# A change to a kernel

A Trainium2 kernel in raw Bass. Each change is traced through the code before it is run; then its result is given, and at the end why.

## The inputs

From the reference program:

~~~python
D_MODEL = 1024
BATCH = 1
SEQ = 256
DEPTH = 2
N_MEM = 256
HEAD_DIM = 64
MIX_WIDTH = D_MODEL
MEM_HEADS = 4
MEM_WIDTH = MEM_HEADS * HEAD_DIM
MAIN_WIDTH = MIX_WIDTH - MEM_WIDTH
SB_HEADS = MAIN_WIDTH // HEAD_DIM
CONV_WIDTH = 3
D_FF = -(-8 * D_MODEL // (3 * 256)) * 256
N_A_LAYERS = DEPTH // 2
N_B_LAYERS = DEPTH - N_A_LAYERS
BLOCK_Q = 128
EPS = 1e-6
CHUNK = 64
N_META = 16
Q_BLOCK = 128
N_MIXERS = 3
NEG_INF = -1e30
REL_BUCKETS = 32
REL_MAX_DIST = 128
REL_HEADS = 16
D_FF_2 = 2816
A_HEADS = 8
A_HD = 64
A_VD = 2 * A_HD
B_HEADS = 16
B_Q_RANK = 256
B_KV_RANK = 256
B_VD = 64
IDX_HEADS = 8
IDX_DIM = 64
TOPK_MAX = 256
C_Q_HEADS = 16
C_KV_HEADS = 2
C_GROUP = C_Q_HEADS // C_KV_HEADS
C_HD = 64
WINDOW = 128
WINDOW_CHUNKS = -(-WINDOW // CHUNK)
C_BEHIND = WINDOW_CHUNKS * CHUNK
_drawn_inputs = setup_inputs
def setup_inputs(seed=0):
    out = dict(first_inputs(seed))
    for name, value in second_inputs(seed + 1).items():
        if name != "x":
            out[name + "_2"] = value
    return out
def setup_inputs(seed=0):
    import zlib
    import numpy as np
    out = dict(_drawn_inputs(seed))
    spreads = {}
    factors = {'kv_norm': 2.742, 'mem_norm': 5.979, 'b_q_norm_2': 8.0}
    for name, (base, spread) in spreads.items():
        noise = np.random.default_rng([zlib.crc32(name.encode()), seed]).standard_normal(out[name].shape)
        drawn = base * np.exp(spread * noise) if base else spread * noise
        out[name] = __import__('jax').numpy.asarray(drawn.astype(out[name].dtype))
    for name, factor in factors.items():
        out[name] = (out[name] * factor).astype(out[name].dtype)
    return out
~~~

## The kernel

This version passes the check below. Parts that the changes do not touch are left out, as marked.

~~~python
from contextlib import ExitStack
import numpy as np
import concourse.bass as bass
from concourse import mybir
F32 = mybir.dt.float32
F32R = mybir.dt.float32r
ACT = mybir.ActivationFunctionType
ALU = mybir.AluOpType
AX = mybir.AxisListType
P = 128
D = 1024
KT = D // P
SEQ = 256
META = 16
TOK = META + SEQ
REAL = slice(META, TOK)
ALL = slice(0, TOK)
F = 2816
FT = F // P
HD = 64
MAIN = 768
MT = MAIN // P
MEM = 256
EPS = 1e-6
HEADS = 16
# ... lines 26 to 33 left out
LOG = KEYS_A + TOK + META
# ... lines 35 to 41 left out
G_MIX, G_KV, G_MEM, G_FFN, G_FINAL, G_FFN1, G_LNMIX, G_FFN2 = 0, 16, 24, 32, 48, 56, 72, 88
G_FIRST = G_FFN
G_CONV, G_LATENT, G_BQ = 104, 122, 126
class Stage:
    def __init__(self, name, count, dmas, size):
        self.name, self.count, self.dmas, self.size, self.first = name, count, dmas, size, None
# ... lines 48 to 51 left out
        for st in stages:
# ... lines 53 to 72 left out
def two_blocks(nc, A, out):
    st, chunks = plan()
    ctx = ExitStack()
    def sb(name, shape, dt=F32, where=ctx):
# ... lines 77 to 79 left out
    with ctx:
# ... lines 81 to 86 left out
        rstd, lnv, ssq, sq = sb("rstd", [P, TOK]), sb("lnv", [P, TOK]), sb("ssq", [P, TOK]), sb("sq", [P, 2, TOK])
        ident, ones, halves, tri = (sb(n, [P, P]) for n in ("ident", "ones", "halves", "tri"))
        eps, gains, small = sb("eps", [P, 1]), sb("gains", [P, P]), sb("small", [P, 4])
        lamb, lprod = sb("lamb", [P, 4, HD]), sb("lprod", [P, 2, HD])
        dots, edots, lam = sb("dots", [P, 2]), sb("edots", [P, 2]), sb("lam", [P, 1])
        vis = sb("vis", [P, LOGB])
        with ExitStack() as one:
# ... lines 94 to 99 left out
            with ExitStack() as ph:
                xin, memin = sb("xin", [P, 2, D], F32, ph), sb("memin", [P, 2, D], F32, ph)
                metain = sb("metain", [META, D], F32, ph)
                vecs, vecs2 = sb("vecs", [P, P], F32, ph), sb("vecs2", [4, P], F32, ph)
# ... lines 104 to 111 left out
        bias = sb("bias", [P, HEADS, LOG])
# ... lines 113 to 140 left out
        bank = ctx.enter_context(nc.psum_tensor("bank", [P, 8, 512], F32))
# ... lines 142 to 144 left out
        head_ready, rest_ready = sem("head_ready"), sem("rest_ready")
        weights_used, drained = sem("weights_used"), sem("drained")
        parts, parts_read = sem("parts"), sem("parts_read")
        x_in, mem_in, meta_in, vec_first, vec_in = (sem(n) for n in ("x_in", "mem_in", "meta_in", "vec_first", "vec_in"))
# ... lines 149 to 151 left out
        vecs_turned, gains_ready, meta_turned = sem("vecs_turned"), sem("gains_ready"), sem("meta_turned")
        turned, x_set = sem("turned"), sem("x_set")
        lam_dots, lam_exp, lam_ready = sem("lam_dots"), sem("lam_exp"), sem("lam_ready")
        sq_ready, ssq_ready, xg_hi_ready, xg_ready = sem("sq_ready"), sem("ssq_ready"), sem("xg_hi_ready"), sem("xg_ready")
        stats_done, ln_done, rstd_ready = sem("stats_done"), sem("ln_done"), sem("rstd_ready")
# ... lines 157 to 175 left out
        xg = (xg_hi, xg_lo)
        prep_cols = [slice(0, MEM)] + [REAL] * 5 + [ALL] * 5 + [REAL]
# ... lines 178 to 182 left out
        PREPS = len(prep_cols)
        xg_first = [KT * sum(bool(t) for t in prep_targets[:e]) for e in range(PREPS + 1)]
        def width(c):
            return c.stop - c.start
        def tile(t, d, c):
            if isinstance(d, int):
                return t[:, d, c]
            return t[:, bass.ds(d, 1), c].rearrange("p a t -> p (a t)")
        def column(t, d):
            return t[:, d:d + 1] if isinstance(d, int) else t[:, bass.ds(d, 1)]
        def across(ap, n):
            return ap.unsqueeze(1).broadcast_to([ap.shape[0], n, ap.shape[1]])
        def landed_at(stage, i, s):
            return chunks.landed[stage.first + s] + 16 * stage.dmas * i
# ... lines 197 to 202 stand in the diff
                self.prep = feeds - 1
                self.hi, self.lo, self.gate, self.up, self.act_cols = hi, lo, gate, up, act_cols
                self.ups, self.downs = st[f"up{n}"], st[f"down{n}"]
                self.acts = FT * n
        one_mem = (act1_hi, act1_lo, gate1, up1, slice(0, SEQ))
        two_mem = (act2_hi, act2_lo, gate2, up2, ALL)
        last_mem = (act2_hi, act2_lo, gate2, up2, slice(0, SEQ))
        ffns = [FeedForward(0, REAL, 3, 1.0, *one_mem), FeedForward(1, REAL, 5, 1.0, *one_mem),
                FeedForward(2, ALL, 7, 0.5, *two_mem), FeedForward(3, ALL, 9, 0.5, *two_mem),
                FeedForward(4, ALL, 10, 0.5, *two_mem), FeedForward(5, REAL, 12, 0.5, *last_mem)]
        order_one = [6, 7, 0, 1, 2, 3, 4, 5]
        outs = [(st["wo0"], 2, REAL, order_one), (st["wo1"], 4, REAL, order_one),
# ... lines 215 to 220 left out
        def _(sp):
# ... lines 222 to 228 left out
            def free(stage, c):
                g = stage.first + c
                if not isinstance(g, int) or g >= 2:
                    sp.wait_ge(rest_ready, g - 1)
            def load(stage, c, s, *sources):
                slot = (stage.first + s) % 2
                free(stage, c)
                for q, src in enumerate(sources):
                    sp.dma_start(part(slot, q), src).then_inc(landed[slot], 16)
# ... lines 238 to 243 stand in the diff
                    load(outs[n][0], c, c % 2, pick(v, 2 * c), pick(v, 2 * c + 1))
            def feed_forward(f, gate, up, down):
                with sp.Fori(0, FT // 2) as i:
                    for s in range(2):
                        load(f.ups, 2 * i + s, s, pick(gate, 2 * i + s), pick(up, 2 * i + s))
                v = tiles(down)
                with sp.Fori(0, KT // 2) as i:
                    for s in range(2):
                        slot = (f.downs.first + s) % 2
# ... lines 253 to 258 stand in the diff
            mixer(st["conv"], (a_in, 0), (a_in, MT), (a_in, 2 * MT))
            out_projection(0, A["w_o"][0])
            feed_forward(ffns[0], tiles(A["w_gate"][0]), tiles(A["w_up"][0]), A["w_down"][0])
            mixer(st["mem1"], (mkv[1], 0), (mkv[1], 2), (b_in, MT))
            mixer(st["stick"], (b_in, 0), (wkv, 0), (wkv, MT))
            out_projection(1, A["w_o"][1])
            feed_forward(ffns[1], tiles(A["w_gate"][1]), tiles(A["w_up"][1]), A["w_down"][1])
            def second_ffn(n, wi, wo):
                feed_forward(ffns[n], tiles(wi, 0, F), tiles(wi, F, 2 * F), wo)
            second_ffn(2, A["ffn1_wi_2"][0], A["ffn1_wo_2"][0])
            aw = tiles(A["a_w_in_2"][0])
# ... lines 270 to 276 left out
            for q in range(2):
                sp.dma_start(part(slot, q), bw[:, :, q * P:(q + 1) * P]).then_inc(landed[slot], 16)
            sp.dma_start(part(slot, 2)[:, :, 0:8], bw[:, :, 576:584]).then_inc(landed[slot], 16)
            sp.dma_start(part(slot, 2)[:, :, 8:P], bw[:, :, 0:P - 8]).then_inc(landed[slot], 16)
            free(win, 1)
            for q in range(2):
                sp.dma_start(part(1 - slot, q), bw[:, :, 256 + q * P:256 + (q + 1) * P]).then_inc(landed[1 - slot], 16)
            for q in range(2):
                sp.dma_start(part(1 - slot, 2)[:, :, q * HD:(q + 1) * HD], bw[:, :, 512:576]).then_inc(landed[1 - slot], 16)
# ... lines 286 to 294 left out
            for t in range(2):
                sp.wait_ge(out_a, t + 1)
                sp.wait_ge(out_v, t + 1)
                sp.dma_start(out[0, t * P:(t + 1) * P, :], ot[:, t, :]).then_inc(stored, 16)
            sp.wait_ge(stored, 32)
        @block.gpsimd
        def _(gp):
# ... lines 302 to 320 left out
            def clear_ssq(e):
                if e:
                    gp.wait_ge(stats_done, e)
                settle(gp.memset(ssq[:, :], 0.0))
            def sum_squares(e, d, s):
# ... lines 326 to 329 left out
                gp.tensor_tensor(ssq[:, c], ssq[:, c], sq[:, s, c], ALU.add).then_inc(ssq_ready, 1)
# ... lines 331 to 340 left out
            gp.dma_start(rbT[:, :], A["rel_bias_2"].rearrange("b h -> h b"), allow_slow_non_contiguous=True).then_inc(rb_in, 16)
# ... lines 342 to 347 left out
            def feed_forward(f):
                with gp.Fori(0, FT // 2) as i:
                    for s in range(2):
                        c = 2 * i + s
                        gate, up = f.gate[:, s, f.act_cols], f.up[:, s, f.act_cols]
                        gp.wait_ge(silu_ready, f.acts + c + 1)
                        gp.wait_ge(drained, f.ups.first + c + 1)
                        gp.tensor_tensor(up, gate, up, ALU.mult).then_inc(act_full, 1)
# ... lines 356 to 362 left out
            gp.wait_ge(weights_used, st["mem1"].first)
# ... lines 364 to 368 left out
            gp.dma_start(skewed.rearrange("q h n -> h q n"), bass.AP(scratch.tensor, 0, [[SPAN, HEADS], [0, P], [1, SPAN]])).then_inc(rows_copied, 16)
            gp.wait_ge(y_ready, 2 * KT)
            gp.memset(bias[:, :, COL_M], 0.0).then_inc(bias_cleared, 1)
            gp.wait_ge(bias_cleared, 1)
            gp.wait_ge(rows_copied, 16)
            for col, q0, rows in ((COL_A, META, P), (COL_B, META + P, P), (COL_M, 0, META)):
                gp.dma_start(bias[0:rows, :, col], bass.AP(skewed.tensor, TOK - 1 - q0,
                             [[HEADS * SPAN - 1, rows], [SPAN, HEADS], [1, width(col)]])).then_inc(bias_in, 16)
# ... lines 377 to 380 left out
            gp.memset(bias[0:HD, :, KEYS_A + TOK - HD:KEYS_A + TOK], NEG).then_inc(bias_ready, 1)
# ... lines 382 to 386 left out
            gp.wait_ge(weights_used, st["win"].first + 1)
            for r in range(2):
                gp.dma_start(uv[:, r, :, :], A["b_w_uv_2"][0][:, r * P:(r + 1) * P, :].rearrange("h p n -> p h n")).then_inc(uv_in, 16)
# ... lines 390 to 401 left out
        def _(act):
# ... lines 403 to 407 left out
            def tables(name):
                act.preload_act_table_set(name)
            def split(stage, pair, s):
                g, slot = stage.first + 2 * pair + s, (stage.first + s) % 2
                act.wait_ge(landed[slot], landed_at(stage, pair, s))
                if not isinstance(g, int) or g >= 2:
                    act.wait_ge(weights_used, g - 1)
                act.activation(w_hi[slot][:, 0:stage.size], raw[slot][:, 0:stage.size], ACT.Copy).then_inc(head_ready, 1)
            def split_ahead(g):
                if g + 2 < len(chunks.at):
                    split(*place(g + 2))
            def prepare(e, d, s, src):
                n = KT * e + d
                if not isinstance(n, int) or n >= 2:
                    act.wait_ge(ssq_ready, n - 1)
                act.activation(sq[:, s, prep_cols[e]], src, ACT.Square).then_inc(sq_ready, 1)
                for t, (hi, _, gain, c) in enumerate(prep_targets[e]):
                    ins = act.activation(tile(hi, d, c), src, ACT.Copy, scale=column(gains, gain + d))
                    if t == len(prep_targets[e]) - 1:
# ... lines 427 to 467 stand in the diff
            act.activation(edots[:, :], dots[:, :], ACT.Exp).then_inc(lam_exp, 1)
            def values_turned(n):
                act.wait_ge(v_turned, n + 1)
                act.activation(vn[:, :, :], bank[:, 6, 0:2 * P].rearrange("p (a b) -> p a b", b=P), ACT.Copy).then_inc(v_ready, 1)
            def mem_chain(u):
                act.wait_ge(m_max, u + 1)
                for q in range(4):
                    ins = act.activation(pm[:, q, :], bank[:, 4 + q // 2, (q % 2) * MEM:(q % 2 + 1) * MEM], ACT.Exp,
                                         bias=nm1[:, q:q + 1], accum_out=sm1[:, q:q + 1])
                ins.then_inc(m_exp, 1)
                values_turned(attends("mem", u))
                act.wait_ge(m_turned, u + 1)
                act.activation(ptm[:, :, :], bank[:, 6:8, :], ACT.Copy).then_inc(m_pt, 1)
            def stick_chain(u):
# ... lines 482 to 484 left out
                act.activation(sl[:, :, :], sl[:, :, :], ACT.Ln, bias=ones[:, 0:1]).then_inc(s_log, 1)
# ... lines 486 to 488 left out
            def pair_end(n, d):
                act.wait_ge(o_done, n + 1)
                act.activation(y_hi[:, d, REAL], bank[:, 3, 0:SEQ], ACT.Copy).then_inc(y_hi_ready, 1)
            def first_mixers(layer):
                m = st[f"mem{layer}"]
                for c in range(2 + MT):
# ... lines 495 to 501 left out
                    else:
                        act.wait_ge(y_full, c - 1)
                        act.activation(y_hi[:, c - 2, REAL], cy[:, c % 2, :], ACT.Copy).then_inc(y_hi_ready, 1)
            def diff_mixer():
                first = st["diff"].first
                for i in range(10):
                    h, b = i - 1, i - 2
                    if 0 <= h < 8:
# ... lines 510 to 512 left out
                        act.activation(aln[:, :, :], aln[:, :, :], ACT.Exp, scale=-0.5).then_inc(a_rms, 1)
                    if b >= 0:
                        act.wait_ge(a_turned, b + 1)
                        act.activation(apt[:, :], bank[:, 3, 0:384], ACT.Copy)
                        act.activation(apt0[:, :], bank[0:META, 4, 0:TOK], ACT.Copy).then_inc(a_pt, 1)
                        act.wait_ge(a_o, b + 1)
                        act.activation(osq[:, :], bank[:, 5, 0:TOK], ACT.Square).then_inc(a_osq, 1)
                    if 0 <= h < 8:
                        act.wait_ge(a_vt, h + 1)
                        act.activation(avn[0:META, 0, :], bank[0:META, 4, 0:P], ACT.Copy)
                        act.activation(avn[:, 1:3, :], bank[:, 4, P:3 * P].rearrange("p (a b) -> p a b", b=P), ACT.Copy).then_inc(a_v, 1)
# ... lines 524 to 528 left out
                    if b >= 0:
                        act.wait_ge(a_osum, b + 1)
                        settle(act.activation(oln[:, :], bank[:, 3, 0:TOK], ACT.Ln, bias=eps[:, 0:1], scale=1.0 / P))
                        act.activation(oln[:, :], oln[:, :], ACT.Exp, scale=-0.5).then_inc(a_orms, 1)
                    if i < 8:
                        act.wait_ge(parts_read, 2 * mixer_order(st["diff"], i) + 2)
                        act.activation(asq[:, :, :], aqkv[:, i % 2, 0:2, :], ACT.Square).then_inc(a_sq, 1)
                    if b >= 0:
                        act.wait_ge(a_oy, b + 1)
                        act.activation(y_hi[:, b, :], oy[:, :], ACT.Copy).then_inc(y_hi_ready, 1)
            def index():
                win, uqi = st["win"].first, st["uqi"].first
                act.wait_ge(drained, win + 1)
# ... lines 542 to 545 left out
                act.activation(rcq[:, 0:SEQ], rcq[:, 0:SEQ], ACT.Exp, scale=-0.5).then_inc(i_rcq, 1)
                act.wait_ge(i_cq, 1)
                act.activation(cq_hi[:, :, :], cq[:, :, :], ACT.Copy).then_inc(i_cq_hi, 1)
                act.wait_ge(drained, win + 2)
# ... lines 550 to 555 left out
                act.activation(rck[:, :], rck[:, :], ACT.Exp, scale=-0.5).then_inc(i_rms, 1)
                split_ahead(win + 1)
                split_ahead(uqi)
                for h in range(8):
# ... lines 560 to 562 left out
                    act.activation(rel[:, h % 2, :], bank[:, (5, 6, 7, 0)[h % 4], 0:LOGB], ACT.Relu, scale=HD ** -0.5).then_inc(i_rel, 1)
                n = 0
                for t, keys in enumerate(KEY_TILES):
                    for half in range(2):
                        act.wait_ge(i_vb, n + 1)
                        k = width(keys)
                        act.activation(vb[0:k, t, half * 512:(half + 1) * 512], bank[0:k, 1 + half, :], ACT.Copy).then_inc(i_vb_out, 1)
                        n += 1
            def pick_mixer():
                index()
                first = st["uq"].first
                for i in range(10):
                    c, b = i - 1, i - 2
                    if 0 <= c < 8:
                        act.wait_ge(b_sums, c + 1)
                        settle(act.activation(lq[:, :], bank[:, 2, 0:4], ACT.Ln, bias=eps[:, 0:1], scale=1.0 / 256))
                        act.activation(rq[:, :], lq[:, :], ACT.Exp, scale=-0.5).then_inc(b_rq, 1)
                    if b >= 0:
                        act.wait_ge(b_turned, b + 1)
                        act.activation(bpt[:, :, :], bank[:, 5:7, 0:384], ACT.Copy)
                        act.activation(bpt0[:, :, :], bank[0:META, 7, :].rearrange("p (e q) -> p e q", e=2), ACT.Copy).then_inc(b_pt, 1)
# ... lines 584 to 590 left out
                    if i < 8:
                        act.wait_ge(drained, first + i + 1)
                        act.activation(qs[:, :, :], qa[:, :, :], ACT.Square).then_inc(b_sq, 1)
                    if b >= 0:
                        act.wait_ge(b_o, b + 1)
                        act.activation(y_hi[:, b, REAL], bank[:, 2, HD:HD + SEQ], ACT.Copy).then_inc(y_hi_ready, 1)
                    if i < 8:
                        split_ahead(first + i)
            def out_projection(n):
                stage, e, c, _ = outs[n]
                for d in range(KT):
                    act.wait_ge(drained, stage.first + d // 2 + 1)
# ... lines 603 to 605 left out
            def feed_forward(f):
                ups, downs = f.ups, f.downs
                inverse_rms(f.prep)
                tables("silu_and_others")
                def up(c, s, stage, pair, parity):
                    split(stage, pair, parity)
                    act.wait_ge(gate_ready, f.acts + c + 1)
                    gate = f.gate[:, s, f.act_cols]
                    act.activation(gate, gate, ACT.Silu).then_inc(silu_ready, 1)
                    act.wait_ge(act_full, f.acts + c + 1)
                    act.activation(tile(f.hi, c, f.act_cols), f.up[:, s, f.act_cols], ACT.Copy).then_inc(act_hi_ready, 1)
                with act.Fori(0, FT // 2 - 1) as i:
                    for s in range(2):
# ... lines 619 to 624 stand in the diff
                        prepare(f.feeds, d, s, tile(x, d, f.cols))
                with act.Fori(0, KT // 2 - 1) as i:
# ... lines 627 to 635 stand in the diff
            inverse_rms(3)
            first_mixers(1)
            out_projection(1)
# ... lines 639 to 646 stand in the diff
            out_projection(2)
            feed_forward(ffns[3])
            feed_forward(ffns[4])
            inverse_rms(10)
            pick_mixer()
            out_projection(3)
            feed_forward(ffns[5])
            for t in range(2):
                act.wait_ge(out_turned, t + 1)
                act.activation(ot[:, t, 0:512], bank[:, 2 * t, :], ACT.Copy).then_inc(out_a, 1)
        @block.vector
        def _(v):
# ... lines 659 to 662 left out
                v.wait_ge(v_step, steps[0])
            def split(stage, pair, s):
                g, slot, n = stage.first + 2 * pair + s, (stage.first + s) % 2, stage.size
                v.wait_ge(head_ready, g + 1)
                v.tensor_tensor(w_lo[slot][:, 0:n], raw[slot][:, 0:n], w_hi[slot][:, 0:n].bitcast(F32), ALU.subtract).then_inc(rest_ready, 1)
            def split_ahead(g):
                if g + 2 < len(chunks.at):
# ... lines 670 to 693 stand in the diff
            settle(v.tensor_copy(small[:, 0:3], bank[:, 6, P:P + 3]))
            v.tensor_scalar(small[:, 0:1], small[:, 0:1], 0.8, None, ALU.mult)
            v.tensor_scalar(small[:, 1:2], small[:, 1:2], HD ** -0.5, None, ALU.mult).then_inc(gains_ready, 1)
            v.wait_ge(meta_turned, 1)
            v.tensor_copy(x[:, :, 0:META], bank[:, 5, 0:KT * META].rearrange("p (d m) -> p d m", m=META))
            v.tensor_tensor(lprod[:, 0, :], lamb[:, 0, :], lamb[:, 1, :], ALU.mult)
            settle(v.tensor_tensor(lprod[:, 1, :], lamb[:, 2, :], lamb[:, 3, :], ALU.mult))
# ... lines 701 to 704 left out
            def take(stage, u, p, to, src, factor, scale=None):
                if p < 2:
                    v.wait_ge(parts, 2 * mixer_order(stage, u) + p + 1)
                else:
                    v.wait_ge(weights_used, stage.first + u + 1)
# ... lines 710 to 713 left out
                ins.then_inc(parts_read if p < 2 else drained, 1)
            def mem_chain(u, take):
                v.wait_ge(m_scores, u + 1)
                v.tensor_reduce(nm1[:, :], bank[:, 4:6, :].rearrange("p e (t m) -> p (e t) m", m=MEM), AX.X, ALU.max, negate=True).then_inc(m_max, 1)
# ... lines 718 to 740 left out
            def pair_end(y_n, d):
                v.wait_ge(y_hi_ready, y_n + 1)
                v.tensor_tensor(y_lo[:, d, REAL], bank[:, 3, 0:SEQ], y_hi[:, d, REAL].bitcast(F32), ALU.subtract).then_inc(y_ready, 1)
# ... lines 744 to 752 left out
            def first_mixers(layer, e):
                m, main = st[f"mem{layer}"], st["stick" if layer else "conv"]
                y0 = KT * layer
                v.wait_ge(rstd_ready, e + 1)
                if not layer:
                    v.memset(cu[:, :, 0:2], 0.0)
                def take_part(u, p):
                    if u < 2:
                        factor, scale = (rstd_m[:, :], None) if p < 2 else (rstd[:, REAL], HD ** -0.5)
# ... lines 762 to 766 left out
                for c in range(2 + MT):
# ... lines 768 to 778 left out
                    else:
                        v.wait_ge(drained, m.first + c + 1)
# ... lines 781 to 785 left out
                        v.tensor_tensor(y_lo[:, c - 2, REAL], cy[:, c % 2, :], y_hi[:, c - 2, REAL].bitcast(F32), ALU.subtract).then_inc(y_ready, 1)
                        next_part(2)
            def diff_mixer():
                stage = st["diff"]
                tiles = tuple(enumerate((COL_A, COL_B, COL_M)))
                v.wait_ge(rstd_ready, 8)
# ... lines 792 to 831 left out
            def index():
# ... lines 833 to 857 left out
                v.wait_ge(weights_used, uqi + 1)
                v.tensor_copy(qi[:, :, :], bank[:, 3:5, :].rearrange("p a (b q) -> p (a b) q", q=SEQ)).then_inc(drained, 1)
# ... lines 860 to 889 left out
            def read_queries(c):
                v.wait_ge(weights_used, st["uq"].first + c + 1)
                v.tensor_copy(qa[:, :, :], bank[:, 0:2, :].rearrange("p a (b q) -> p (a b) q", q=SEQ)).then_inc(drained, 1)
# ... lines 893 to 928 left out
            def out_projection(n):
                stage, e, c, _ = outs[n]
                for i in range(4):
                    v.wait_ge(weights_used, stage.first + i + 1)
                    add_to_x(2 * i, 2 * (i % 2), c, 1.0)
                    add_to_x(2 * i + 1, 2 * (i % 2) + 1, c, 1.0).then_inc(drained, 1)
# ... lines 935 to 937 left out
            def feed_forward(f):
                ups, downs, e = f.ups, f.downs, f.feeds
                n = width(f.cols)
                v.wait_ge(rstd_ready, f.prep + 1)
                if f.acts:
                    v.wait_ge(act_ready, f.acts)
                def up(c, s, first, stage, pair):
                    v.wait_ge(weights_used, ups.first + c + 1)
                    if not first:
                        v.wait_ge(act_ready, f.acts + c - 1)
                    v.tensor_tensor(f.gate[:, s, f.act_cols], bank[:, 2 * s, 0:n], rstd[:, f.cols], ALU.mult).then_inc(gate_ready, 1)
                    v.tensor_tensor(f.up[:, s, f.act_cols], bank[:, 2 * s + 1, 0:n], rstd[:, f.cols], ALU.mult).then_inc(drained, 1)
                    split(stage, pair, s)
                for s in range(2):
                    up(s, s, True, ups, 1)
                with v.Fori(1, FT // 2 - 1) as i:
                    for s in range(2):
                        up(2 * i + s, s, False, ups, i + 1)
                for s in range(2):
                    up(FT - 2 + s, s, False, downs, 0)
                def down(d, s):
                    v.wait_ge(weights_used, downs.first + d + 1)
                    add_to_x(d, 4 + s, f.cols, f.scale).then_inc(drained, 1)
                    if e < PREPS:
                        prepare(e, d, s, tile(x, d, f.cols))
                with v.Fori(0, KT // 2 - 1) as i:
# ... lines 964 to 972 stand in the diff
            feed_forward(ffns[0])
            first_mixers(1, 3)
            out_projection(1)
            feed_forward(ffns[1])
            v.wait_ge(rstd_ready, 6)
            for d in range(KT):
                v.scalar_tensor_tensor(out=x[:, d, REAL], in0=x[:, d, REAL], scalar=gains[:, G_FINAL + d:G_FINAL + d + 1],
                                       in1=rstd[:, REAL], op0=ALU.mult, op1=ALU.mult).then_inc(x_set, 1)
# ... lines 981 to 986 stand in the diff
            feed_forward(ffns[3])
            feed_forward(ffns[4])
            pick_mixer()
            out_projection(3)
            feed_forward(ffns[5])
            for t in range(2):
                v.wait_ge(out_turned, t + 1)
                v.tensor_copy(ot[:, t, 512:D], bank[:, 2 * t + 1, :]).then_inc(out_v, 1)
        @block.tensor
        def _(pe):
            mm = pe.matmul
            def product(to, slot, at, moving, cols, order=range(KT), before=None, start=True, stop=True):
                hi, lo = moving
                for i, k in enumerate(order):
                    if before:
                        before(i, k)
                    w = slice(at + k * P, at + (k + 1) * P)
                    mm(to, lhsT=w_hi[slot][:, w], rhs=hi[:, k, cols], start=start and i == 0, stop=False)
                    mm(to, lhsT=w_hi[slot][:, w], rhs=lo[:, k, cols], start=False, stop=False)
                    ins = mm(to, lhsT=w_lo[slot][:, w], rhs=hi[:, k, cols], start=False, stop=stop and i == len(order) - 1)
                return ins
            def operand(e):
                return lambda i, k: pe.wait_ge(xg_ready, xg_first[e] + i + 1)
            def stats(e):
                c = prep_cols[e]
# ... lines 1012 to 1040 stand in the diff
                for d in range(KT):
                    ins = turn(bank[:, 5, d * META:(d + 1) * META], metain[:, d * P:(d + 1) * P], META)
                ins.then_inc(meta_turned, 1)
            def half(e):
                return slice(HD * e, HD * (e + 1))
            def turn_values(g, q):
                pe.wait_ge(drained, g + 1)
                for t in range(2):
                    ins = turn(bank[:, 6, t * P:(t + 1) * P], qkv[:, q, 2, t * P:(t + 1) * P])
                ins.then_inc(v_turned, 1)
            def mem_steps(u, g, q, mixer, y_n):
                def scores():
                    pe.wait_ge(drained, g + 1)
# ... lines 1054 to 1058 left out
                def turn_probs():
                    pe.wait_ge(m_probs, u + 1)
                    pe.wait_ge(v_ready, attends("mem", u) + 1)
# ... lines 1062 to 1102 left out
            def mixer_part(stage, u, p, moving, cols, before=None):
                g, n = stage.first + u, mixer_order(stage, u)
                if p == 0:
                    pe.wait_ge(rest_ready, g + 1)
                if p == 2 or n in (0, 8, 16):
                    if g:
                        pe.wait_ge(drained, g)
                else:
                    pe.wait_ge(parts_read, 2 * n - 1 + p)
                product(bank[:, p, 0:width(cols)], g % 2, p * KT * P, moving, cols, before=before).then_inc(parts if p < 2 else weights_used, 1)
            def first_mixers(layer, e):
# ... lines 1114 to 1116 left out
                for u in range(3 + MT):
                    g, n = m.first + u, KT * layer + u
                    for p in range(3):
                        if steps[p] and p == 0:
                            steps[0]()
                        if n == 0 and p == 2:
                            other_inputs()
                        if u < 2:
                            mixer_part(m, u, p, *(mems if p < 2 else own), before=operand(e) if u == 0 and p == 2 else None)
                        elif u < 2 + MT:
# ... lines 1127 to 1133 stand in the diff
                    if u < 2:
                        steps = mem_steps(2 * layer + u, g, u % 2, mixer_order(m, u), n)
                    else:
                        steps = stick_steps(u - 2, g, u % 2, mixer_order(main, u - 2), n) if layer and u < 2 + MT else [None] * 4
            def diff_steps(h):
                q = h % 2
                def sums():
                    pe.wait_ge(a_sq, h + 1)
# ... lines 1142 to 1146 left out
                def turn_values():
                    pe.wait_ge(drained, st["diff"].first + h + 1)
# ... lines 1149 to 1171 left out
                def outputs():
# ... lines 1173 to 1177 left out
                    mm(bank[:, 5, META + P:TOK], lhsT=avn[:, 2, :], rhs=apt[:, SEQ:384], start=False, stop=True).then_inc(a_o, 1)
                def out_sums():
                    pe.wait_ge(a_osq, h + 1)
                    mm(bank[:, 3, 0:TOK], lhsT=ones[:, :], rhs=osq[:, :], start=True, stop=True).then_inc(a_osum, 1)
# ... lines 1182 to 1203 left out
            def index():
                win, uqi = st["win"].first, st["uqi"].first
                pe.wait_ge(rest_ready, win + 1)
                pe.wait_ge(drained, win)
# ... lines 1208 to 1211 left out
                ins.then_inc(weights_used, 1)
                pe.wait_ge(rest_ready, win + 2)
# ... lines 1214 to 1220 left out
                ins.then_inc(weights_used, 1)
# ... lines 1222 to 1229 left out
                pe.wait_ge(rest_ready, uqi + 1)
                pe.wait_ge(i_cq_ready, 1)
                latent_product(uqi, 3).then_inc(weights_used, 1)
                pe.wait_ge(i_kid, 1)
                pe.wait_ge(drained, uqi + 1)
# ... lines 1235 to 1302 left out
            def pick_mixer():
                index()
                stage, steps = st["uq"], [pick_steps(c) for c in range(8)]
                for i in range(10):
# ... lines 1307 to 1309 left out
                    if i < 8:
                        pe.wait_ge(rest_ready, g + 1)
                        pe.wait_ge(drained, g)
# ... lines 1313 to 1322 left out
                    if i < 8:
                        latent_product(g, 0, (2, 3)).then_inc(weights_used, 1)
                    if outputs:
                        outputs()
            def out_piece(n, i, q, order, before=None, **flags):
                stage, _, cols, _ = outs[n]
# ... lines 1329 to 1332 left out
            def early(n, p):
                i, q = p // 2, p % 2
                pe.wait_ge(rest_ready, outs[n][0].first + i + 1)
                pe.wait_ge(drained, outs[n][0].first)
                out_piece(n, i, q, outs[n][3][:EARLY], y_there(n), stop=False)
            def out_projection(n, begun):
                stage, _, _, order = outs[n]
                for i in range(4):
                    g = stage.first + i
                    pe.wait_ge(rest_ready, g + 1)
                    pe.wait_ge(drained, max(g - 1, stage.first))
                    for q in range(2):
                        if 2 * i + q < begun:
                            ins = out_piece(n, i, q, order[EARLY:], y_there(n, EARLY), start=False)
                        else:
                            ins = out_piece(n, i, q, order, y_there(n) if i == 0 else None)
# ... lines 1349 to 1377 stand in the diff
                def acts_there(i, k):
                    if k in (0, FT - 2):
                        pe.wait_ge(act_ready, f.acts + (FT if k else FT - 2))
                with pe.Fori(0, KT // 2) as i:
                    for s in range(2):
                        pe.wait_ge(rest_ready, downs.first + 2 * i + s + 1)
# ... lines 1384 to 1390 stand in the diff
            first_mixers(1, 3)
            out_projection(1, 3)
            feed_forward(ffns[1])
            stats(5)
            feed_forward(ffns[2])
            diff_mixer()
            out_projection(2, 3)
            feed_forward(ffns[3])
            feed_forward(ffns[4])
# ... lines 1400 to 1402 left out
            for t in range(2):
                for d in range(KT):
                    if t == 0:
                        pe.wait_ge(drained, ffns[5].downs.first + d + 1)
                    ins = turn(bank[:, 2 * t + d // 4, (d % 4) * P:(d % 4 + 1) * P], x[:, d, META + t * P:META + (t + 1) * P])
                ins.then_inc(out_turned, 1)
NAMES = ("x", "mem", "mix_norm", "a_in", "conv_w", "b_in", "kv_norm", "w_kv_shared", "w_mem_kv", "w_o", "ffn_norm", "w_gate",
# ... lines 1410 to 1412 left out
def kernel(**inputs):
# ... lines 1414 to 1417 left out
    A = {n: nc.dram_tensor(f"in_{n}", arrays[f"in_{n}"].shape, F32, kind="ExternalInput").ap() for n in NAMES}
# ... lines 1419 to 1421 left out
~~~

## The check

Each version is built for the chip and then run in the instruction-level simulator with its race detector on. The run must end, and the outputs must be finite and agree with the reference within bounds. A version can fail by a data race, a semaphore race, a deadlock, NaN or inf, wrong values, a read of memory that it has not written, or a refusal by the build. The simulator fills memory that was never written with NaN and refuses most reads of bytes that still belong to an earlier tile.

## Change 1, to the kernel above

~~~diff
--- before.py
+++ after.py
@@ -197,6 +197,12 @@
         def place(g):
             stage, i = chunks.at[g]
             return stage, i // 2, i % 2
+        def rows_of(w):
+            return w.rearrange({1: "(t p) -> t p", 2: "l (t p) -> (l t) p"}[len(w.shape)], p=P)
+        def input_tile(n):
+            return bank[:, n // 2, (n % 2) * SEQ:(n % 2 + 1) * SEQ]
+        def stats_bank(e):
+            return bank[:, 7 if e else 0, 0:width(prep_cols[e])]
         class FeedForward:
             def __init__(self, n, cols, feeds, scale, hi, lo, gate, up, act_cols):
                 self.n, self.cols, self.feeds, self.scale = n, cols, feeds, scale
@@ -238,6 +244,8 @@
             def mixer(stage, *columns):
                 for c in range(stage.count):
                     load(stage, c, c % 2, *(pick(v, j + c) for v, j in columns))
+                    if stage is st["mem0"]:
+                        (x_input if c == 0 else other_vectors)()
             def out_projection(n, w):
                 v = tiles(w)
                 for c in range(4):
@@ -253,6 +261,20 @@
                         free(f.downs, 2 * i + s)
                         sp.dma_start(raw[slot][:, 0:F].rearrange("p (k n) -> p k n", n=P),
                                      pick(v, 2 * i + s)).then_inc(landed[slot], 16)
+            def x_input():
+                sp.dma_start(xin[:, :, :], A["x"][0].rearrange("(t p) n -> p t n", p=P)).then_inc(x_in, 16)
+            def other_vectors():
+                for w, r in ((A["ffn_norm"], G_FFN), (A["final_norm"], G_FINAL), (A["ln_ffn1_2"], G_FFN1), (A["ln_mix_2"], G_LNMIX),
+                             (A["ln_ffn2_2"], G_FFN2), (A["conv_w"][0], G_CONV), (A["b_latent_norm_2"][0], G_LATENT), (A["b_q_norm_2"][0], G_BQ)):
+                    src = rows_of(w)
+                    sp.dma_start(vecs[r:r + src.shape[0], :], src).then_inc(vec_in, 16)
+                sp.dma_start(vecs2[0:1, :], A["a_subln_2"]).then_inc(vec_in, 16)
+                for r in range(2):
+                    for half in range(2):
+                        sp.dma_start(vecs2[1 + r:2 + r, half * HD:(half + 1) * HD], A["a_qk_norm_2"][0, r:r + 1, :]).then_inc(vec_in, 16)
+                sp.dma_start(metain[:, :], A["meta_tokens_2"]).then_inc(meta_in, 16)
+                sp.dma_start(lamb[:, :, :], bass.AP(A["a_lambda_2"].tensor, A["a_lambda_2"].offset, [[0, P], [HD, 4], [1, HD]])).then_inc(vec_in, 16)
+            sp.dma_start(memin[:, :, :], A["mem"][0].rearrange("(t p) n -> p t n", p=P)).then_inc(mem_in, 16)
             a_in, b_in, wkv = tiles(A["a_in"][0]), tiles(A["b_in"][0]), tiles(A["w_kv_shared"])
             mkv = [tiles(A["w_mem_kv"][l]) for l in range(2)]
             mixer(st["mem0"], (mkv[0], 0), (mkv[0], 2), (a_in, 3 * MT))
@@ -427,41 +449,27 @@
                         ins.then_inc(xg_hi_ready, 1)
             def inverse_rms(e):
                 c = prep_cols[e]
-                tables("natural_log_exp_and_others")
                 act.wait_ge(stats_done, e + 1)
-                act.activation(lnv[:, c], bank[:, 7, 0:width(c)], ACT.Ln, bias=eps[:, 0:1], scale=1.0 / D).then_inc(ln_done, 1)
+                act.activation(lnv[:, c], stats_bank(e), ACT.Ln, bias=eps[:, 0:1], scale=1.0 / D).then_inc(ln_done, 1)
                 act.wait_ge(ln_done, e + 1)
                 act.activation(rstd_m[:, c] if e == 0 else rstd[:, c], lnv[:, c], ACT.Exp, scale=-0.5).then_inc(rstd_ready, 1)
             def y_head(n, d, c, src):
                 act.activation(y_hi[:, d, c], src, ACT.Copy).then_inc(y_hi_ready, 1)
-            def vector(w, r, done):
-                src = w.rearrange({1: "(t p) -> t p", 2: "l (t p) -> (l t) p"}[len(w.shape)], p=P)
-                act.dma_start(vecs[r:r + src.shape[0], :], src).then_inc(done, 16)
-            act.dma_start(memin[:, :, :], A["mem"][0].rearrange("(t p) n -> p t n", p=P)).then_inc(mem_in, 16)
-            vector(A["mix_norm"], G_MIX, vec_first)
-            vector(A["kv_norm"], G_KV, vec_first)
-            vector(A["mem_norm"], G_MEM, vec_first)
-            act.dma_start(xin[:, :, :], A["x"][0].rearrange("(t p) n -> p t n", p=P)).then_inc(x_in, 16)
-            for w, r in ((A["ffn_norm"], G_FFN), (A["final_norm"], G_FINAL), (A["ln_ffn1_2"], G_FFN1), (A["ln_mix_2"], G_LNMIX),
-                         (A["ln_ffn2_2"], G_FFN2), (A["conv_w"][0], G_CONV), (A["b_latent_norm_2"][0], G_LATENT), (A["b_q_norm_2"][0], G_BQ)):
-                vector(w, r, vec_in)
-            act.dma_start(vecs2[0:1, :], A["a_subln_2"]).then_inc(vec_in, 16)
-            for r in range(2):
-                for half in range(2):
-                    act.dma_start(vecs2[1 + r:2 + r, half * HD:(half + 1) * HD], A["a_qk_norm_2"][0, r:r + 1, :]).then_inc(vec_in, 16)
-            act.dma_start(metain[:, :], A["meta_tokens_2"]).then_inc(meta_in, 16)
-            act.dma_start(lamb[:, :, :], bass.AP(A["a_lambda_2"].tensor, A["a_lambda_2"].offset, [[0, P], [HD, 4], [1, HD]])).then_inc(vec_in, 16)
+            for w, r in ((A["mix_norm"], G_MIX), (A["kv_norm"], G_KV), (A["mem_norm"], G_MEM)):
+                src = rows_of(w)
+                act.dma_start(vecs[r:r + src.shape[0], :], src).then_inc(vec_first, 16)
             tables("natural_log_exp_and_others")
             act.wait_ge(gains_ready, 1)
             act.wait_ge(consts, 1)
             for d in range(KT):
-                act.wait_ge(turned, d + 1)
-                prepare(0, d, d % 2, bank[:, d % 4, 0:MEM])
+                act.wait_ge(turned, d // 2 + 1)
+                prepare(0, d, d % 2, input_tile(d))
             split(*place(0))
+            inverse_rms(0)
             for d in range(KT):
-                act.wait_ge(x_set, d + 1)
-                prepare(1, d, d % 2, x[:, d, REAL])
-            inverse_rms(0)
+                act.wait_ge(turned, (KT + d) // 2 + 1)
+                act.activation(x[:, d, REAL], input_tile(KT + d), ACT.Copy)
+                prepare(1, d, d % 2, input_tile(KT + d))
             split(*place(1))
             inverse_rms(1)
             act.wait_ge(lam_dots, 1)
@@ -619,6 +627,7 @@
                         up(2 * i + s, s, ups, i + 1, s)
                 for s in range(2):
                     up(FT - 2 + s, s, downs, 0, s)
+                tables("natural_log_exp_and_others")
                 def down(d, s):
                     act.wait_ge(drained, downs.first + d + 1)
                     if f.feeds < PREPS:
@@ -627,9 +636,11 @@
                     for s in range(2):
                         down(2 * i + s, s)
                         split(downs, i + 1, s)
-                for d in (KT - 2, KT - 1):
-                    down(d, d % 2)
-                    split_ahead(downs.first + d)
+                down(KT - 2, 0)
+                split_ahead(downs.first + KT - 2)
+                down(KT - 1, 1)
+                if f.n != 1:
+                    split_ahead(downs.first + KT - 1)
             first_mixers(0)
             out_projection(0)
             feed_forward(ffns[0])
@@ -639,8 +650,9 @@
             feed_forward(ffns[1])
             inverse_rms(5)
             for d in range(KT):
-                act.wait_ge(x_set, KT + d + 1)
+                act.wait_ge(x_set, d + 1)
                 prepare(6, d, d % 2, x[:, d, ALL])
+            split_ahead(ffns[1].downs.first + KT - 1)
             feed_forward(ffns[2])
             inverse_rms(7)
             diff_mixer()
@@ -670,24 +682,20 @@
                     split(*place(g + 2))
             def prepare(e, d, s, src):
                 if prep_targets[e]:
-                    v.wait_ge(xg_hi_ready, xg_first[e] + d + 1)
+                    v.wait_ge(xg_hi_ready, xg_first[e] + (d // 2 * 2 + 2 if e < 2 else d + 1))
                 for t, (hi, lo, gain, cols) in enumerate(prep_targets[e]):
                     ins = v.scalar_tensor_tensor(out=tile(lo, d, cols), in0=src, scalar=column(gains, gain + d),
                                                  in1=tile(hi, d, cols).bitcast(F32), op0=ALU.mult, op1=ALU.subtract)
                     if t == len(prep_targets[e]) - 1:
                         ins.then_inc(xg_ready, 1)
             v.wait_ge(vecs_turned, 1)
-            v.tensor_copy(gains[:, 0:G_FIRST], bank[:, 6, 0:G_FIRST]).then_inc(gains_ready, 1)
+            v.tensor_copy(gains[:, 0:G_FIRST], bank[:, 7, 0:G_FIRST]).then_inc(gains_ready, 1)
             v.wait_ge(gains_ready, 1)
             for d in range(KT):
-                prepare(0, d, d % 2, bank[:, d % 4, 0:MEM])
+                prepare(0, d, d % 2, input_tile(d))
             split(*place(0))
             for d in range(KT):
-                v.wait_ge(turned, KT + d + 1)
-                v.tensor_copy(x[:, d, REAL], bank[:, d % 4, 0:SEQ]).then_inc(x_set, 1)
-                if d > 0:
-                    prepare(1, d - 1, (d - 1) % 2, x[:, d - 1, REAL])
-            prepare(1, KT - 1, 1, x[:, KT - 1, REAL])
+                prepare(1, d, d % 2, input_tile(KT + d))
             split(*place(1))
             v.wait_ge(vecs_turned, 2)
             v.tensor_copy(gains[:, G_FIRST:P], bank[:, 6, G_FIRST:P])
@@ -964,9 +972,11 @@
                     for s in range(2):
                         down(2 * i + s, s)
                         split(downs, i + 1, s)
-                for d in (KT - 2, KT - 1):
-                    down(d, d % 2)
-                    split_ahead(downs.first + d)
+                down(KT - 2, 0)
+                split_ahead(downs.first + KT - 2)
+                down(KT - 1, 1)
+                if f.n != 1:
+                    split_ahead(downs.first + KT - 1)
             first_mixers(0, 1)
             out_projection(0)
             v.wait_ge(rows_stored, 16)
@@ -981,6 +991,7 @@
                 if d > 0:
                     prepare(6, d - 1, (d - 1) % 2, x[:, d - 1, ALL])
             prepare(6, KT - 1, 1, x[:, KT - 1, ALL])
+            split_ahead(ffns[1].downs.first + KT - 1)
             feed_forward(ffns[2])
             diff_mixer()
             out_projection(2)
@@ -1012,29 +1023,31 @@
                 pe.wait_ge(ssq_ready, KT * (e + 1))
                 if e:
                     pe.wait_ge(rstd_ready, e)
-                mm(bank[:, 7, 0:width(c)], lhsT=ones[:, :], rhs=ssq[:, c], start=True, stop=True).then_inc(stats_done, 1)
+                mm(stats_bank(e), lhsT=ones[:, :], rhs=ssq[:, c], start=True, stop=True).then_inc(stats_done, 1)
             def turn(to, src, rows=P):
                 return pe.transpose(out=to, in_=src, identity=ident[0:rows, 0:rows])
             pe.wait_ge(ident_ready, 1)
             pe.wait_ge(vec_first, 48)
-            turn(bank[:, 6, 0:G_FIRST], vecs[0:G_FIRST, :], G_FIRST).then_inc(vecs_turned, 1)
-            pe.wait_ge(mem_in, 16)
+            turn(bank[:, 7, 0:G_FIRST], vecs[0:G_FIRST, :], G_FIRST).then_inc(vecs_turned, 1)
             for n in range(2 * KT):
                 d, src = n % KT, (memin, xin)[n // KT]
-                if n == KT:
-                    pe.wait_ge(x_in, 16)
-                if n == KT + 4:
+                if d == 0:
+                    pe.wait_ge((mem_in, x_in)[n // KT], 16)
+                if n == 2 * KT - 2:
+                    pe.wait_ge(gains_ready, 1)
+                for t in range(2):
+                    ins = turn(input_tile(n)[:, t * P:(t + 1) * P], src[:, t, d * P:(d + 1) * P])
+                if n % 2:
+                    ins.then_inc(turned, 1)
+                if n == KT - 1:
                     pe.wait_ge(consts, 1)
+                    pe.wait_ge(xg_ready, 2)
                     stats(0)
-                if 4 <= n < KT + 4:
-                    pe.wait_ge(xg_ready, n - 3)
-                elif n >= KT + 4:
-                    pe.wait_ge(x_set, n - KT - 3)
-                turn(bank[:, d % 4, 0:P], src[:, 0, d * P:(d + 1) * P])
-                turn(bank[:, d % 4, P:2 * P], src[:, 1, d * P:(d + 1) * P]).then_inc(turned, 1)
+            pe.wait_ge(rstd_ready, 1)
+            pe.wait_ge(xg_ready, KT)
             def other_inputs():
                 pe.wait_ge(vec_in, 16 * 14)
-                pe.wait_ge(gains_ready, 1)
+                pe.wait_ge(xg_ready, 2 * KT)
                 turn(bank[:, 6, 0:P], vecs[:, :])
                 turn(bank[:, 6, P:P + 3], vecs2[0:3, :], 3).then_inc(vecs_turned, 1)
                 pe.wait_ge(meta_in, 16)
@@ -1127,7 +1140,7 @@
                             mixer_part(main, u - 2, p, *(shared if p and layer else own))
                         elif layer:
                             early(1, p)
-                        if u == 0 and p == 2:
+                        if u == 0 and p == (0 if layer else 2):
                             stats(e)
                         if steps[p + 1]:
                             steps[p + 1]()
@@ -1349,29 +1362,21 @@
                     ins.then_inc(weights_used, 1)
             def feed_forward(f):
                 ups, downs, n = f.ups, f.downs, width(f.cols)
-                def up(c, s, before=None):
+                def up(c, s):
                     pe.wait_ge(rest_ready, ups.first + c + 1)
                     pe.wait_ge(drained, ups.first + c - 1)
                     for q in range(2):
-                        ins = product(bank[:, 2 * s + q, 0:n], (ups.first + s) % 2, q * KT * P, xg, f.cols,
-                                      before=before if q == 0 else None)
+                        ins = product(bank[:, 2 * s + q, 0:n], (ups.first + s) % 2, q * KT * P, xg, f.cols)
                     ins.then_inc(weights_used, 1)
-                if f.prep == 6:
-                    pe.wait_ge(rest_ready, ups.first + 2)
-                    pe.wait_ge(drained, ups.first)
-                    for k in range(KT):
-                        pe.wait_ge(xg_ready, xg_first[f.prep] + k + 1)
-                        for s in range(2):
-                            for q in range(2):
-                                ins = product(bank[:, 2 * s + q, 0:n], (ups.first + s) % 2, q * KT * P, xg, f.cols, [k],
-                                              start=k == 0, stop=k == KT - 1)
-                            if k == KT - 1:
-                                ins.then_inc(weights_used, 1)
-                    stats(f.prep)
-                else:
-                    up(0, 0, operand(f.prep))
-                    stats(f.prep)
-                    up(1, 1)
+                pe.wait_ge(rest_ready, ups.first + 1)
+                pe.wait_ge(drained, ups.first)
+                for k in range(KT):
+                    pe.wait_ge(xg_ready, xg_first[f.prep] + k + 1)
+                    for q in range(2):
+                        ins = product(bank[:, q, 0:n], ups.first % 2, q * KT * P, xg, f.cols, [k], start=k == 0, stop=k == KT - 1)
+                ins.then_inc(weights_used, 1)
+                stats(f.prep)
+                up(1, 1)
                 with pe.Fori(1, FT // 2) as i:
                     for s in range(2):
                         up(2 * i + s, s)
@@ -1384,7 +1389,6 @@
                         pe.wait_ge(drained, downs.first + 2 * i + s - 1)
                         product(bank[:, 4 + s, 0:n], (downs.first + s) % 2, 0, (f.hi, f.lo), f.act_cols, range(FT),
                                 acts_there).then_inc(weights_used, 1)
-            pe.wait_ge(x_set, KT)
             first_mixers(0, 1)
             out_projection(0, 0)
             feed_forward(ffns[0])
~~~

### Trace

1. Hunks in order.
- Helpers: `input_tile(n)` is bank `n // 2`, half `n % 2`, 256 columns; `stats_bank(0)` is bank 0, otherwise bank 7.
- SP: `memin` load first; `x_input` after chunk 0 of `mem0`; `other_vectors` after later chunks; `mem_in`, `x_in`, `vec_in`, `meta_in`.
- ACT: Ln table load moves out of `inverse_rms` into `feed_forward`; prepares 0 and 1 read `input_tile`; ACT now writes `x[:, d, REAL]`; `inverse_rms(0)` earlier; `x_set` wait becomes `d + 1`; one `split_ahead` deferred for `f.n == 1`.
- DVE: `xg_hi_ready` wait in pairs for `e < 2`; gains come from bank 7; the copy into `x` and its `x_set` go; same deferred split.
- PE: 16 input tiles in banks 0 to 7; `turned` once per pair; `stats(0)` into bank 0; new waits; `stats(e)` at `p == 0` in layer 1; first up chunk rewritten; `pe.wait_ge(x_set, KT)` removed.

2. Does `vec_in` still reach `16 * 14`? `other_vectors` issues 8 + 1 + 4 + 1 = 14 DMAs on `vec_in`, total 224. It runs once if `mem0.count` is 2; the plan is left out, but `if u < 2: mixer_part(m, ...)` uses two chunks. Chunk c = 1 has g = 1, so `free` does not wait, and the loads issue at once. `vec_first` keeps 3 × 16 = 48.

3. Bank sharing in the input phase. PE writes tiles 0,1 to bank 0, then `turned` = 1; ACT d = 0, 1 waits `turned >= 1`, so both transposes are done. Tile 15: `turned >= (8 + 7) // 2 + 1 = 8`, the eighth increment. DVE prepare(0, 0) waits `xg_hi_ready >= 2`, after ACT's reads of both halves; ACT instructions are in a strict FIFO per the Trainium skill, "PSUM — Partial Sum Buffer", and the Square read precedes the Copy carrying the increment. For e = 1, d = 7: `xg_first[1] + 8 = 16`. ACT and DVE never hold one bank together here.

4. Bank 7: the gains transpose, then tiles 14, 15. `if n == 2 * KT - 2: pe.wait_ge(gains_ready, 1)` follows the DVE copy out of bank 7. Closed by that wait. `stats(1)` into bank 7 comes after `other_inputs`, which waits `xg_ready >= 16`, the last DVE read of tile 15.

5. Bank 0 for `stats(0)`: `pe.wait_ge(xg_ready, 2)` covers DVE reads of tiles 0, 1, hence ACT's. `ssq_ready >= 8` needs ACT's eight Squares, which need only `turned >= 4`, already issued. ACT runs `split(place(0))` then `inverse_rms(0)`, waiting `stats_done >= 1`; no cycle. The first mixer matmul into bank 0 follows `pe.wait_ge(rstd_ready, 1)`; banks 1 and 2 follow `pe.wait_ge(xg_ready, KT)`. Banks 5, 6 in `other_inputs` and banks 4, 5 in `scores` follow `xg_ready >= 2 * KT`.

6. ACT's new `act.activation(x[:, d, REAL], input_tile(KT + d), ACT.Copy)` has no increment. The first DVE access to `x` REAL is `add_to_x` in `out_projection(0)`; DVE has long since waited `xg_hi_ready >= 16`, raised by a later ACT instruction than the copy of d = 7. The removed `pe.wait_ge(x_set, KT)` guarded banks 0 to 3, replaced in step 5. `x_set` now counts only the eight final-norm writes, so ACT's `d + 1` matches 1 to 8.

7. DVE readers of `x_set`. The removed block held eight increments. The DVE loop after the final norm begins `for d in range(KT):` with `.then_inc(x_set, 1)` and `prepare(6, d - 1, ...)`; `prepare` waits on `xg_hi_ready`, which ACT raises only after `x_set >= d`, so the same-engine read of `x[:, d - 1]` is ordered through ACT. No printed PE wait on `x_set` remains.

8. Table sets. `inverse_rms` no longer loads the Ln/Exp set. `feed_forward` calls `inverse_rms(f.prep)` before `tables("silu_and_others")` and reloads the Ln set before the downs, so every later `inverse_rms` finds it active; the start has its own load.

9. Deferred split for ffns[1]. Let D = `downs.first`; chunks D+8, D+9 are ups 0, 1 of ffns[2]. Both engines split D+8 inside ffns[1] and D+9 after prepare 6. `head_ready` and `rest_ready` still rise in g order. PE's ffns[2] waits `rest_ready >= D+9` (chunk D+8), runs k = 0..7 on `xg_ready`, then `stats(6)`, then `up(1, 1)` waits `rest_ready >= D+10`. ACT splits D+9 before `inverse_rms(6)`; it needs `weights_used >= D+8`, met by the downs. SP's load of D+9 needs `rest_ready >= D+8`, met. The chain completes.

10. New first up chunk. `pe.wait_ge(drained, ups.first)` is stronger than the old `ups.first - 1`; it needs DVE's drain of the last out-projection chunk or down, which does not depend on this chunk. Two groups interleave in banks 0 and 1, each with `start` at k = 0; distinct banks, so neither clears the other's bits. `stats(f.prep)` follows one `weights_used` increment; DVE waits `rstd_ready` first and then `weights_used >= ups.first + 1`. Counts unchanged.

11. `stats(3)` moved to u = 0, p = 0 of layer 1. It waits `ssq_ready >= 32`, needing ACT prepare(3, 7), which needs `drained` of the last down of ffns[0]; none of this needs PE's p = 1 or 2. `rstd_ready >= 3` covers the earlier read of bank 7. ACT's `inverse_rms(3)` then writes `rstd[:, REAL]`; DVE's last reads of the old `rstd` in ffns[0] ups precede the downs, whose `drained` ACT waited on. The other effect: `stats_done = 4` lets GpSimd `clear_ssq(4)`, safe after the matmul read.

12. `inverse_rms(0)` earlier and `lnv`: written by ACT, read after `ln_done`; `eps` after `consts`. For `ssq` in prep 1, GpSimd clears after `stats_done >= 1`, and ACT's prepare n = 8 waits `ssq_ready >= 7`, n = 10 waits 9; `stats(0)` precedes all x transposes, so no cycle.

13. `vecs` reads: the first turn reads rows 0:32 after `vec_first`; SP DMAs write rows 32 upward, disjoint. SBUF aliasing of `xin`, `vecs` with later buffers is in lines left out, and `lamb` has none (outer context); all are consumed by PE at the same or earlier points.

14. Weighing. Every new PSUM access was traced to a wait, and the counts on `turned`, `vec_in`, `x_set`, `rest_ready` close. The riskiest new access is tiles 14, 15 and `stats(1)` sharing bank 7, closed by `pe.wait_ge(gains_ready, 1)` and `pe.wait_ge(xg_ready, 2 * KT)`; next is the increment-free ACT write of `x`, ordered through `xg_hi_ready`. A residual race is possible but none is shown; the forecast is a pass.

Verdict before the run: it passes the check (chance of passing: 70 in 100).

### Result

The version passed the check.

## Why change 1 passed

A near version failed with a data race:

~~~text
PsumBankConflict: PSUM bank conflict (core 0): DVE READ(bank) and the earlier Activation READ(bank) both use PSUM bank 0, partitions 0-31, and nothing orders them: the earlier instruction is Activation instruction #7 and engine DVE is only synchronized with Activation instructions through #5.
Prior Instruction I-1308 : ACT Activation out=[dt.float32r@mg_hi_set+256:[[2048, 128], [1, 256]]] in=[dt.float32@bank_set+256:[[4096, 128], [1, 256]], 0, dt.float32@gains_set+25:[[128, 128], [1, 1]], 0] func=ActivationFunctionType.Copy  update:S[xg_hi_ready]++1
[cut]
~~~

From that version to this one:

~~~diff
--- before.py
+++ after.py
@@ -683,5 +683,5 @@
             def prepare(e, d, s, src):
                 if prep_targets[e]:
-                    v.wait_ge(xg_hi_ready, xg_first[e] + d + 1)
+                    v.wait_ge(xg_hi_ready, xg_first[e] + (d // 2 * 2 + 2 if e < 2 else d + 1))
                 for t, (hi, lo, gain, cols) in enumerate(prep_targets[e]):
                     ins = v.scalar_tensor_tensor(out=tile(lo, d, cols), in0=src, scalar=column(gains, gain + d),
~~~

The weak point is the new packing: `input_tile(n)` puts tiles `2j` and `2j + 1` in one bank, and both ACT and DVE read them. The Trainium skill, "PSUM — Partial Sum Buffer", states that two engines on one bank and quadrant collide, read against read and on disjoint columns included. The message applies the same rule.

In the near version DVE waited for `xg_first[e] + d + 1`, which is 1 for e = 0, d = 0. That covers ACT's reads only through its Copy of tile 0. I-1308 reads `bank_set+256` with `gains_set+25` (`G_MEM` + 1), so it is ACT's Copy of tile 1, the other half of bank 0. The DVE instruction is cut from the message; it is likely the read of tile 0.

The line `d // 2 * 2 + 2 if e < 2` raises the wait to 2, 2, 4, 4, 6, 6, 8, 8 above `xg_first[e]`. DVE enters a bank only after the Copy of its odd tile, ACT's last tile read there. In the input phase ACT reads bank 0 again only in `inverse_rms(0)`, after `stats(0)`, which PE holds behind `pe.wait_ge(xg_ready, 2)`.

The kernel before the change also had `d + 1`. There prepare 0 used `bank[:, d % 4, 0:MEM]`, one tile per bank, refilled only after `pe.wait_ge(xg_ready, n - 3)`, and prepare 1 read `x` in SBUF. The chip: not run.

The trace in hindsight. Step 3 decided it: `xg_hi_ready >= 2` before DVE's first read of bank 0. Step 14 ranked bank 7 riskiest; the near run faulted on step 3's pair.

Step 5: the Squares "need only `turned >= 4`" is false; ACT also waits on `gains_ready`, `consts` and `ssq_ready >= n - 1`.
Step 13: "all are consumed by PE" is false; DVE reads `lamb` into `lprod`.
Step 10: "stronger than the old `ups.first - 1`" is false for `f.prep == 6`; that old branch already had `pe.wait_ge(drained, ups.first)`.

Resting on left-out lines, among others: step 2 (`mem0.count`, `mem0.first`), step 3 (`prep_targets` behind `xg_first[1]` = 8), step 6 (`add_to_x`), step 13 (aliasing). The pass settles these and the residual race for the simulator.

To carry over. When a change packs two tiles into one PSUM bank that ACT and DVE both read, check that the second engine's wait counts the first engine's last read of the whole bank, not just of its own tile.
